# A change to a kernel

A Trainium2 kernel in raw Bass. Each change is traced through the code before it is run; then its result is given, and at the end why.

## The inputs

From the reference program:

~~~python
D_MODEL = 1024
BATCH = 1
SEQ = 256
DEPTH = 4
DEC_BATCH = 8
DEC_SEQ = 4
PAST_LEN = 2048
PAGE_SIZE = 128
N_MIXERS = 3
N_RWKV = (DEPTH + 2) // 3
N_GDN = (DEPTH + 1) // 3
N_HGRN = DEPTH // 3
N_VRES = N_RWKV - 1
RWKV_N = 64
RWKV_H = D_MODEL // RWKV_N
DECAY_LORA = 64
AAA_LORA = 64
MV_LORA = 32
GATE_LORA = 128
RWKV_LNX_EPS = 64e-5
GDN_H = 8
GDN_DK = 128
GDN_DV = 128
GDN_CONV = 4
GDN_CHUNK = 64
GDN_QK = GDN_H * GDN_DK
GDN_VD = GDN_H * GDN_DV
GDN_CONV_DIM = 2 * GDN_QK + GDN_VD
GDN_IN = GDN_CONV_DIM + GDN_VD + 2 * GDN_H
HGRN_DK = 128
HGRN_H = D_MODEL // HGRN_DK
HGRN_DV = D_MODEL // HGRN_H
HGRN_CHUNK = 32
HGRN_FK = HGRN_H * HGRN_DK
HGRN_VD = HGRN_H * HGRN_DV
HGRN_IN = 2 * HGRN_FK + 2 * HGRN_VD
D_FF = 2816
FFN_CONV = 3
NORM_EPS = 1e-6
L2_EPS = 1e-6
kernel_name = 'hybrid_rwkv7_gdn_hgrn2_convffn_step'
~~~

The reference program's inputs, by name, type and shape:

~~~text
x_prompt: float32 [1, 256, 1024]
x_sample: float32 [8, 4, 1024]
state_rwkv_shift: float32 [2, 8, 1024]
state_rwkv_wkv: float32 [2, 8, 16, 64, 64]
state_gdn_conv: float32 [1, 8, 3, 3072]
state_gdn_S: float32 [1, 8, 8, 128, 128]
state_hgrn_S: float32 [1, 8, 8, 128, 128]
state_ffn_conv: float32 [4, 8, 2, 5632]
norm_mix_pre: float32 [4, 1024]
norm_mix_post: float32 [4, 1024]
norm_ffn_pre: float32 [4, 1024]
norm_ffn_post: float32 [4, 1024]
rwkv_mix: float32 [2, 6, 1024]
rwkv_w_rkv: float32 [2, 3, 1024, 1024]
rwkv_w0: float32 [2, 1024]
rwkv_w1: float32 [2, 1024, 64]
rwkv_w2: float32 [2, 64, 1024]
rwkv_a0: float32 [2, 1024]
rwkv_a1: float32 [2, 1024, 64]
rwkv_a2: float32 [2, 64, 1024]
rwkv_v0: float32 [1, 1024]
rwkv_v1: float32 [1, 1024, 32]
rwkv_v2: float32 [1, 32, 1024]
rwkv_g1: float32 [2, 1024, 128]
rwkv_g2: float32 [2, 128, 1024]
rwkv_k_k: float32 [2, 1024]
rwkv_k_a: float32 [2, 1024]
rwkv_r_k: float32 [2, 16, 64]
rwkv_lnx_w: float32 [2, 1024]
rwkv_lnx_b: float32 [2, 1024]
rwkv_w_o: float32 [2, 1024, 1024]
gdn_w_in: float32 [1, 1024, 4112]
gdn_conv_w: float32 [1, 4, 3072]
gdn_a_log: float32 [1, 8]
gdn_dt_bias: float32 [1, 8]
gdn_norm_w: float32 [1, 128]
gdn_w_o: float32 [1, 1024, 1024]
hgrn_w_in: float32 [1, 1024, 4096]
hgrn_lb: float32 [4, 1024]
hgrn_norm_w: float32 [1, 128]
hgrn_w_o: float32 [1, 1024, 1024]
ffn_w_up: float32 [4, 1024, 5632]
ffn_conv_w: float32 [4, 3, 5632]
ffn_w_down: float32 [4, 2816, 1024]
~~~

## The kernel

This version passes the check below. Parts that the changes do not touch are left out, as marked.

~~~python
from contextlib import ExitStack
import concourse.bass as bass
from concourse import mybir
F32 = mybir.dt.float32
F32R = mybir.dt.float32r
U32 = mybir.dt.uint32
ALU = mybir.AluOpType
ACT = mybir.ActivationFunctionType
AX_X = mybir.AxisListType.X
P = 128
D = 1024
KC = D // P
NPR = 256
NB = 8
NT = 4
NS = NB * NT
T = NPR + NS
# ... lines 18 to 26 left out
CH = 64
NCH = NPR // CH
CH_LEVELS = 6
# ... lines 30 to 69 left out
def build(nc, A, OUT):
    ctx = ExitStack()
    with ctx:
        def sb(name, shape, dt=F32):
            return ctx.enter_context(nc.sbuf_tensor(name, shape, dt))
        plan = weight_plan()
        sems = {}
        def sem(name):
            if name not in sems:
                sems[name] = ctx.enter_context(nc.semaphore(name))
            return sems[name]
# ... lines 81 to 97 left out
        ysb = sb("ysb", [P, 2, 512])
# ... lines 99 to 101 left out
        ident = sb("ident", [P, P])
        ones = sb("ones", [P, P])
        bones = sb("bones", [P, P])
        mark_cell = sb("mark_cell", [P, 1])
        low = sb("low", [P, LEVELS, P])
# ... lines 107 to 112 stand in the diff
        below32 = sb("below32", [P, NS])
        rows4 = sb("rows4", [P, NB])
        seg64 = sb("seg64", [P, T])
        hmask = sb("hmask", [P, CH_LEVELS, CH // 2])
# ... lines 117 to 140 left out
        bk = [bank[0][:, :], bank[1][:, :]] + [wide[i // 2][:, (i % 2) * 512:(i % 2 + 1) * 512] for i in range(6)]
        hist = flat("A7")[:, 0:704].rearrange("p (b r) -> p b r", b=NB)
        last = flat("A7")[:, 704:704 + 792].rearrange("p (b r) -> p b r", b=NB + 1)
        g16 = tm[0:16, :, :].rearrange("p a b -> p (a b)")[:, 9 * P:9 * P + 3 * T].rearrange("p (q t) -> p q t", q=3)
        X, H, SQ = act3("X"), act3("H"), act3("SQ")
        S = [act3(f"A{i}") for i in range(9)]
        AR = flat("A4", 2).rearrange("p (q c t) -> p q c t", q=2, c=KC)
        same = rs[:, :, 0:P]
        def heads64(ap):
            return ap.rearrange("p (c t) -> p c t", c=KC)
        HALF = (slice(0, 64), slice(64, 128))
        QUARTER = ((slice(0, 32), slice(32, 64)), (slice(64, 96), slice(96, 128)))
        Z = flat("H", 3)
        LT = [heads64(Z[:, i * 512:(i + 1) * 512]) for i in range(2)]
        TF = [heads64(Z[:, 1024 + i * 512:1536 + i * 512]) for i in range(2)]
        TT = [heads64(Z[:, 2048 + i * 512:2560 + i * 512]) for i in range(NCH)]
        KAR = [Z[:, 4096 + i * 1024:5120 + i * 1024].rearrange("p (c q t) -> p c q t", c=KC, q=2) for i in range(2)]
        sLTL = Z[:, 6144:6400].rearrange("p (q m t) -> p q m t", q=2, m=4)
        sMN = Z[:, 6400:6656].rearrange("p (m q t) -> p m q t", m=4, q=2)
        sNRB = Z[:, 6656:6784].rearrange("p (m t) -> p m t", m=4)
        sE = Z[:, 6784:6912].rearrange("p (m t) -> p m t", m=4)
# ... lines 162 to 168 stand in the diff
        state_stage = US
        sVK = rs[:, :, :].rearrange("p a b -> p (a b)").rearrange("p (q m v) -> p q m v", q=2, m=4)
        sB = nu[:, 0, :].rearrange("p (m v) -> p m v", m=4)
# ... lines 172 to 182 left out
        gQK = [heads64(Z[:, 3072 + g * 512:3584 + g * 512]) for g in range(2)]
        gKd = [Z[:, 4096 + n * 512:4608 + n * 512].rearrange("p (m k) -> p m k", m=4) for n in range(NCH)]
        hQK = Z[:, 6144:6400].rearrange("p (b t) -> p b t", b=2)
        hOS = Z[:, 6528:6656]
# ... lines 187 to 197 left out
        KQG = flat("A6", 2).rearrange("p (q h t) -> p q h t", q=2, h=8)
# ... lines 199 to 202 left out
        FOUR = QUARTER[0] + QUARTER[1]
        def chunk(n):
            return slice(n * CH, n * CH + CH)
        def halves(ap, h, which):
            return ap.rearrange("p (b i t) -> p b i t", i=2, t=h)[:, :, which, :]
        def all_halves(ap, h, which):
            return ap.rearrange("p c (b i t) -> p c b i t", i=2, t=h)[:, :, :, which, :]
# ... lines 210 to 233 left out
        filled = {"scalar": sem("filled_for_scalar"), "vector": sem("filled_for_vector")}
        drained = {"scalar": sem("drained_by_scalar"), "vector": sem("drained_by_vector")}
        landed = [sem(f"weights_landed{i}") for i in range(RING)]
        slab_used = sem("slab_used")
        told = {}
        seen = {}
        def signal(name):
            told[name] = told.get(name, 0) + 1
            return sem(name)
        def after(eng, name, n=1):
# ... lines 244 to 352 left out
        def _(pe):
            state = {"slab": 0, "lin": 0, "spare": 0}
            def slab():
# ... lines 356 to 546 left out
            def invert64(j, r, between):
                B_ = S[1]
                for g in range(2):
                    n = 2 * r + g
                    for q in range(2):
                        b = spare() if q else 2 + g
                        pe.wait_ge(*freed(b))
                        for c in range(KC):
                            for hh, rows in enumerate(HALF):
# ... lines 556 to 559 left out
                        result("vector", b)
                    unit(between)
                levels64([TT[2 * r], TT[2 * r + 1]], [("inverse", j, 2 * r), ("inverse", j, 2 * r + 1)], between, True)
            def unit(between):
# ... lines 564 to 572 stand in the diff
                        if l == 1:
                            pe.wait_ge(sem("inverse_begun"), after(pe, "inverse_begun"))
                        else:
# ... lines 576 to 599 stand in the diff
                        kt[g] = mark[names_[g]] = result("vector", b)
                        unit(between)
                        if not woven:
                            unit(between)
# ... lines 604 to 680 left out
            def woven(emit, n):
# ... lines 682 to 694 left out
                        last_mm["mm"] = nc.tensor.matmul(bk[b][TOK[hh], c * 64:c * 64 + 64], B_[rows, c, chunk(n)],
                                                         AR[rows, 1, c, chunk(n)], start=True, stop=True)
# ... lines 697 to 706 left out
                            last_mm["mm"] = nc.tensor.matmul(
                                bk[b][TOK[hh], i * P:(i + 1) * P].rearrange("p (q t) -> p q t", q=2), K_[rows, c, chunk(n)],
                                AR[rows, :, c, chunk(n)], start=True, stop=True)
# ... lines 710 to 718 left out
                            last_mm["mm"] = nc.tensor.matmul(bk[b][TOK[hh], c * 64:c * 64 + 64], src[rows, c, chunk(n)],
                                                             ident[rows, rows], start=True, stop=True)
# ... lines 721 to 734 left out
                        last_mm["mm"] = nc.tensor.matmul(bk[4][rows, c * 64:c * 64 + 64], KAR[n % 2][rows, c, 0, :], Vt[rows, c, :],
                                                         start=(n == 0 or c == 0), stop=(n == 0))
# ... lines 737 to 744 left out
                            last_mm["mm"] = nc.tensor.matmul(bk[4][TOK[hh], c * 64:c * 64 + 64], AR[rows, 0, c, chunk(n)], s0[rows, c, :],
                                                             start=False, stop=(c == KC - 1))
# ... lines 747 to 754 left out
                            last_mm["mm"] = nc.tensor.matmul(bk[5][rows, c * 64:c * 64 + 64], s0[rows, c, :], AR[rows, 1, c, chunk(n)],
                                                             start=(c == 0), stop=False)
# ... lines 757 to 764 left out
                        last_mm["mm"] = nc.tensor.matmul(bk[4][rows, c * 64:c * 64 + 64], TT[n][rows, c, :], RS[rows, c, :],
                                                         start=True, stop=True)
# ... lines 767 to 779 left out
                        last_mm["mm"] = nc.tensor.matmul(bk[b][HALF[hh], c * 64:c * 64 + 64], Bt[rows, c, :], US[rows, c, :],
                                                         start=False, stop=True)
# ... lines 782 to 796 left out
                        last_mm["mm"] = nc.tensor.matmul(bk[5][HALF[hh], c * 64:c * 64 + 64], US[rows, c, :], NRB[n % 2][rows, c, :],
                                                         start=False, stop=(n == 0 or c == KC - 1))
# ... lines 799 to 813 left out
                                last_mm["mm"] = nc.tensor.matmul(bk[b][TOKQ[hh][p], o * P + m * 32:o * P + m * 32 + 32],
                                                                 (w, a, w)[o], (a, w, r)[o], start=True, stop=True)
# ... lines 816 to 825 left out
                            last_mm["mm"] = nc.tensor.matmul(
                                bk[b][TOKQ[hh][p], m * 64:m * 64 + 64].rearrange("p (q t) -> p q t", q=2), K_[rows, c, NPR:T],
                                AR[rows, :, c, NPR:T], start=True, stop=True)
# ... lines 829 to 839 left out
                                last_mm["mm"] = nc.tensor.matmul(bk[b][TOKQ[hh][p], q * 256 + m * 64:q * 256 + m * 64 + 64],
                                                                 which[q][rows, 2 * m + p, NPR:T], ident[rows, rows],
                                                                 start=True, stop=True)
# ... lines 843 to 852 left out
                            last_mm["mm"] = nc.tensor.matmul(bk[b][rows, m * 32:m * 32 + 32], sLTL[rows, 0, m, :], sT0[rows, 1, m, :],
                                                             start=True, stop=True)
# ... lines 855 to 864 left out
                            last_mm["mm"] = nc.tensor.matmul(bk[b][rows, m * 32:m * 32 + 32], sE[rows, m, :], sT0[rows, 0, m, :],
                                                             start=True, stop=True)
# ... lines 867 to 879 left out
                            last_mm["mm"] = nc.tensor.matmul(bk[b][HALF[hh], i * 64:i * 64 + 64], sin[p][rows, i * 64:i * 64 + 64],
                                                             ident[rows, rows], start=True, stop=True)
# ... lines 882 to 905 left out
                            last_mm["mm"] = nc.tensor.matmul(
                                bk[bs[p]][rows, 0:64].rearrange("p (q t) -> p q t", q=2)[:, :, i * NT:(i + 1) * NT],
                                sst[rows, p, i * 64:i * 64 + 64], AR[rows, :, c, NPR + i * NT:NPR + (i + 1) * NT],
                                start=False, stop=(i == NB - 1))
# ... lines 910 to 969 left out
                            last_mm["mm"] = nc.tensor.matmul(bk[b][TOK[hh], i * 64:i * 64 + 64], sst[rows, p, i * 64:i * 64 + 64],
                                                             ident[rows, rows], start=True, stop=True)
# ... lines 972 to 1016 left out
            def gate_parameters():
                pe.wait_ge(sem("decay_ready"), after(pe, "decay_ready"))
                pe.wait_ge(*freed(6))
                for q in range(2):
                    src = g16[:, 2 * q, :]
# ... lines 1022 to 1102 left out
            def gdn_values(n):
                V = S[2]
# ... lines 1105 to 1113 left out
            def gdn_chain(n):
                KG, QG = KQG[:, 0], KQG[:, 1]
# ... lines 1116 to 1230 left out
            def gdn_sample_heads(hb):
                V = S[2]
# ... lines 1233 to 1339 left out
            def hgrn_sample_begin():
                V, KD = S[4], S[6]
# ... lines 1342 to 1351 left out
            def hgrn_chain():
                V, KD, QG = S[4], S[6], S[5]
# ... lines 1354 to 1484 left out
        def _(act):
            n_taken = {"n": 0}
            def take():
                n_taken["n"] += 1
                return n_taken["n"]
# ... lines 1490 to 1493 left out
            def log_and_exp():
                nc.scalar.preload_act_table_set("natural_log_exp_and_others")
# ... lines 1496 to 1510 left out
            def psb():
                return bk[act_bank[n_taken["n"] - 1]]
# ... lines 1513 to 1635 left out
            def rwkv(j):
# ... lines 1637 to 1669 left out
                for c in range(KC):
                    ins = fn(S[2][:, c, :], S[1][:, c, :], ACT.Identity, bias=omka[:, j, c:c + 1], scale=pcol("k_a", j, c))
# ... lines 1672 to 1817 left out
            def gdn():
# ... lines 1819 to 1833 left out
                dst = (S[1], S[4], S[2])
                def qkv(n):
# ... lines 1836 to 1838 left out
                    ins = two_part(d[:, 0:NPR], d[:, NPR:T].rearrange("p (b t) -> p b t", b=NB), cv[:, 0:NPR],
# ... lines 1840 to 1901 left out
            def gate_decays():
# ... lines 1903 to 1908 left out
                for i in range(4):
                    v = psb()[FOUR[i], 128:160].rearrange("p (q a b e) -> p q a b e", q=2, a=2, b=2)
                    fn(gsam[FOUR[i], 0, :], v[:, 0, 0, :, i], ACT.Copy)
                    ins = fn(gsam[FOUR[i], 1, :], v[:, 1, 1, :, i], ACT.Copy)
                ins.then_inc(drained["scalar"], 1)
# ... lines 1914 to 1942 left out
            def gdn_chain(n):
# ... lines 1944 to 1952 left out
                if n == NCH - 1:
                    act.wait_ge(drained["vector"], mark["gsample_o", 1] + 1)
                    fn(Z[:, 1024:1280].rearrange("p (c t) -> p c t", c=KC), S[5][:, :, NPR:T], ACT.Square).then_inc(signal("square_ready"), 1)
                    mark["gsquare", NCH] = told["square_ready"]
                fn(Z[:, 0:512].rearrange("p (c t) -> p c t", c=KC), S[5][:, :, chunk(n)], ACT.Square).then_inc(signal("square_ready"), 1)
# ... lines 1958 to 1985 left out
            def hgrn():
                n0 = plan.index(("hin", 4))
                pre_norm(n0)
                dst = (S[1], S[0], S[8], S[4])
# ... lines 1990 to 1994 left out
                    act.wait_ge(sem("distance_exp"), told["distance_exp"])
                for slab in range(16):
                    for c in (2 * slab, 2 * slab + 1):
# ... lines 1998 to 2008 stand in the diff
                        act.wait_ge(sem("exp_cumulated"), told["exp_cumulated"])
                    if slab == 11:
                        act.wait_ge(sem("to_end_ready"), after(act, "to_end_ready"))
                        fn(S[6], S[6], ACT.Exp).then_inc(signal("exp_to_end"), 1)
                        act.wait_ge(sem("exp_to_end"), told["exp_to_end"])
                    if 9 <= slab <= 14:
                        away(slab - 8)
                    if slab == 14:
                        fn(S[8], S[8], ACT.Silu).then_inc(signal("gate_ready"), 1)
                        act.wait_ge(sem("gate_ready"), told["gate_ready"])
                        log_and_exp()
# ... lines 2020 to 2086 left out
            def rows_in(n, r0, src):
                act.dma_start(stage[r0:r0 + src.shape[0], n * P:(n + 1) * P], src).then_inc(sem("params_landed"), 16)
# ... lines 2089 to 2158 left out
        def _(dve):
            V = nc.vector
            n_taken = {"n": 0}
            def take():
                n_taken["n"] += 1
                return n_taken["n"]
            def psb():
                return bk[vec_bank[n_taken["n"] - 1]]
            def stt(out, a, s, b, o0=ALU.mult, o1=ALU.mult):
                return V.scalar_tensor_tensor(out=out, in0=a, scalar=s, in1=b, op0=o0, op1=o1)
            def tt(out, a, b, op=ALU.mult):
                return V.tensor_tensor(out, a, b, op)
            def ts(out, a, s1, s2=None, o0=ALU.mult, o1=None):
                if s2 is None:
                    return V.tensor_scalar(out, a, s1, None, o0)
                return V.tensor_scalar(out, a, s1, s2, o0, o1)
            def bc(ap, shape):
                return ap.to_broadcast(list(shape))
            def pre_norm(kind, i, name):
                dve.wait_ge(sem("rstd_ready"), after(dve, "rstd_ready"))
                for c in range(KC):
                    ins = stt(H[:, c, :], X[:, c, :], pcol(kind, i, c), rstd[:, :])
# ... lines 2181 to 2197 left out
            def split_lo(n):
                dve.wait_ge(sem("hi_ready"), after(dve, "hi_ready"))
                raw = ring[:, n % RING, 0:slab_size(n)]
                tt(w_lo[:, n % RING, 0:slab_size(n)], raw, w_hi[:, hi_slot(n), 0:slab_size(n)],
                   ALU.subtract).then_inc(signal("lo_ready"), 1)
# ... lines 2203 to 2206 left out
                    dve.wait_ge(sem("vector_chain"), told["vector_chain"])
                    tt(X[:, c, :], X[:, c, :], scratch[:, c, :], ALU.add).then_inc(signal("x_ready"), 1)
                dve.wait_ge(sem("x_ready"), told["x_ready"])
            def conv(n_in, n_out, width, coef, name):
# ... lines 2211 to 2214 left out
                dve.wait_ge(sem("vector_chain"), told["vector_chain"])
                for j in range(1, width):
                    ins = stt(o[:, 0:n], e[:, j:j + n], coef(j), o[:, 0:n], ALU.mult, ALU.add)
                    if j < width - 1:
                        ins.then_inc(signal("vector_chain"), 1)
                        dve.wait_ge(sem("vector_chain"), told["vector_chain"])
# ... lines 2221 to 2266 left out
            def rwkv(j):
# ... lines 2268 to 2274 left out
                dve.wait_ge(sem("vector_chain"), told["vector_chain"])
# ... lines 2276 to 2310 left out
                for c in range(KC):
                    ins = stt(H[:, c, :], S[4][:, c, :], pcol("k_k", j, c), S[7][:, c, :])
                ins.then_inc(signal("vector_chain"), 1)
# ... lines 2314 to 2316 left out
                dve.wait_ge(sem("vector_chain"), told["vector_chain"])
                stt(B, B, -1.0, H).then_inc(signal("keys_made"), 1)
                if not j:
                    dve.wait_ge(sem("masks_ready"), after(dve, "masks_ready"))
                for c in range(KC):
                    if c == 2:
                        split_lo(slabs[8])
                    ins = V.tensor_tensor_scan(S[7][:, c, :], seg64[:, :], S[6][:, c, :], 0.0, ALU.mult, ALU.add)
                ins.then_inc(signal("vector_chain"), 1)
# ... lines 2326 to 2352 left out
                for m in range(1, 4):
                    split_lo(plan.index(("rwo", j, m)))
                post_norm("mix_post", 3 * j)
            def over(mask, n, m):
                return mask[:, None, :].to_broadcast([P, n, m])
            def invert64(r, between):
                for g in range(2):
                    n = 2 * r + g
# ... lines 2361 to 2394 stand in the diff
                            next(between, None)
                for _ in between:
                    pass
# ... lines 2398 to 2430 left out
            def bonus(j):
                for n in range(NCH + 1):
# ... lines 2433 to 2437 left out
                    tt(x, x, over_time("lnx_b", j, w), ALU.add).then_inc(signal("bonus_made"), 1)
                    yield
                dve.wait_ge(sem("bonus_made"), told["bonus_made"])
            def post(j, n):
# ... lines 2442 to 2444 left out
                stt(o, psb()[:, 0:w].rearrange("p (c t) -> p c t", c=KC), -1.0 / 64, o, ALU.mult, ALU.add).then_inc(drained["vector"], 1)
# ... lines 2446 to 2454 left out
                tt(o, o, S[7][:, :, columns(n)], ALU.add).then_inc(signal("vector_chain"), 1)
# ... lines 2456 to 2462 left out
            def prepare(n):
                dve.wait_ge(filled["vector"], take())
                tt(NRB[n % 2], heads64(psb()), over(mask64[:, 1, :], KC, CH)).then_inc(drained["vector"], 1)
                dve.wait_ge(drained["vector"], n_taken["n"])
                yield
                for half in range(2):
                    dve.wait_ge(filled["vector"], take())
                    tt(KAR[n % 2][:, 4 * half:4 * half + 4].rearrange("p c q t -> p c (q t)"),
                       psb().rearrange("p (c t) -> p c t", c=4),
                       mask64[:, 0:2, :].rearrange("p q t -> p (q t)")[:, None, :].to_broadcast([P, 4, P])).then_inc(
# ... lines 2473 to 2478 left out
            def chain(n):
# ... lines 2480 to 2488 left out
                if n:
                    tt(s1, s0, heads64(psb()), ALU.add).then_inc(drained["vector"], 1)
# ... lines 2491 to 2557 left out
            def gdn():
# ... lines 2559 to 2563 left out
                for n in range(GT):
# ... lines 2565 to 2568 left out
                    if n == 0:
                        stt(g16[:, 1, :], g16[:, 1, :], 0.0, g16[:, 2, :], ALU.max, ALU.add).then_inc(signal("vector_chain"), 1)
                        dve.wait_ge(sem("vector_chain"), told["vector_chain"])
                        ts(g16[:, 1, :], g16[:, 1, :], gpar[:, 2:3]).then_inc(signal("vector_chain"), 1)
                        dve.wait_ge(sem("vector_chain"), told["vector_chain"])
                        V.tensor_tensor_scan(g16[:, 2, :], seg64[0:16, :], g16[:, 1, :], 0.0, ALU.mult, ALU.add).then_inc(signal("decay_ready"), 1)
# ... lines 2575 to 2583 left out
                Q, K, EG, QG = S[1], S[4], S[6], S[7]
# ... lines 2585 to 2588 left out
                tt(hD2, hD, over(mask32[:, 6, :], 2, NS)).then_inc(signal("vector_chain"), 1)
# ... lines 2590 to 2611 left out
            def exponents():
                dve.wait_ge(drained["scalar"], mark["gate_copied"])
                for i in range(2):
                    dve.wait_ge(filled["vector"], take())
                    for q in range(2):
                        m = 2 * i + q
                        for g in range(2):
                            d = gD[g].rearrange("p (n m t) -> p n m t", n=2, m=4)[:, :, m, :]
                            ins = tt(d, psb()[:, q * NPR + g * P:q * NPR + (g + 1) * P].rearrange("p (n t) -> p n t", n=2),
                                     gparam[:, 1, 2 * g:2 * g + 2, m:m + 1].to_broadcast([P, 2, 64]), ALU.subtract)
                    ins.then_inc(drained["vector"], 1)
# ... lines 2623 to 2629 left out
                tt(hD, hD, over(below32[:, :], 2, NS), ALU.min).then_inc(signal("exponents_ready"), 1)
# ... lines 2631 to 2636 left out
            def masks(hb, q):
# ... lines 2638 to 2641 left out
                src = KQG[:, q, 4 * hb:4 * hb + 4, NPR:T].rearrange("p i (n t) -> p i n t", n=NB)
                V.tensor_copy(masked[q][:, :, 0:252].rearrange("p i (n s) -> p i n s", n=NB - 1)[:, :, :, 0:NT], src[:, :, 0:NB - 1, :])
                V.tensor_copy(masked[q][:, :, 252:256], src[:, :, NB - 1, :]).then_inc(signal("masked_ready"), 1)
                dve.wait_ge(sem("masked_ready"), told["masked_ready"])
            def gdn_invert(between):
                for g in range(2):
                    dve.wait_ge(filled["vector"], take())
                    tt(flat64(LT[g]), psb(), gD[g]).then_inc(drained["vector"], 1)
                    dve.wait_ge(filled["vector"], take())
                    dve.wait_ge(drained["vector"], n_taken["n"] - 1)
                    tt(LT[g], LT[g], gparam[:, 2, 2 * g:2 * g + 2, :].rearrange("p n m -> p (n m)")[:, :, None].to_broadcast(
                        [P, KC, CH])).then_inc(signal("gram_ready"), 1)
                    tt(flat64(gQK[g]), psb(), gD[g]).then_inc(drained["vector"], 1)
                    dve.wait_ge(drained["vector"], n_taken["n"])
# ... lines 2656 to 2669 stand in the diff
                return ap.rearrange("p c t -> p (c t)")
            def gdn_first_fill():
                yield from gdn_sample_begin()
# ... lines 2673 to 2694 left out
            def gdn_chain(n):
# ... lines 2696 to 2706 left out
                for hh in range(2):
# ... lines 2708 to 2710 left out
                    if n:
                        tt(d, d, u, ALU.add).then_inc(drained["vector"], 1)
# ... lines 2713 to 2729 left out
            def gdn_post(n):
# ... lines 2731 to 2734 left out
                tt(o, o, Z[:, a:a + w].rearrange("p (c t) -> p c t", c=KC)).then_inc(signal("post_free"), 1)
# ... lines 2736 to 2739 left out
            def gdn_sample_begin():
# ... lines 2741 to 2744 left out
                for i in range(4):
                    ins = tt(hQK[FOUR[i], :, 32 * i:32 * i + 32], psb()[FOUR[i], 64:128].rearrange("p (b t) -> p b t", b=2), hD[FOUR[i]])
                ins.then_inc(drained["vector"], 1)
# ... lines 2748 to 2756 left out
                tt(hT0[:, 0], hLT, over(mask32[:, 2, :], 2, NS)).then_inc(signal("vector_chain"), 1)
                dve.wait_ge(filled["vector"], take())
                tt(hT0[:, 1], psb()[:, 0:64].rearrange("p (b t) -> p b t", b=2), over(mask32[:, 3, :], 2, NS)).then_inc(drained["vector"], 1)
# ... lines 2760 to 2762 left out
                tt(t, t, over(mask32[:, 5, :], 4, NS), ALU.add).then_inc(signal("sample_begun"), 1)
# ... lines 2764 to 2766 left out
                tt(hE, psb()[:, 0:64].rearrange("p (b t) -> p b t", b=2), over(mask32[:, 4, :], 2, NS)).then_inc(drained["vector"], 1)
# ... lines 2768 to 2770 left out
                tt(hTT, psb()[:, 0:64].rearrange("p (b t) -> p b t", b=2), hT0[:, 0], ALU.add).then_inc(drained["vector"], 1)
                dve.wait_ge(drained["vector"], n_taken["n"])
                yield
            def gdn_sample_heads(hb):
# ... lines 2775 to 2786 left out
                for half in range(2):
                    for i in range(4):
# ... lines 2789 to 2793 left out
                        tt(d, d, psb(), ALU.add).then_inc(drained["vector"], 1)
# ... lines 2795 to 2801 left out
            def hgrn():
                n0 = plan.index(("hin", 4))
                split_lo(n0)
                dve.wait_ge(sem("rstd_ready"), after(dve, "rstd_ready"))
                split_tiles(lambda c: stt(H[:, c, :], X[:, c, :], pcol("mix_pre", 2, c), rstd[:, :]), H, "A7", "H", "h_split")
                for slab in range(1, 6):
                    split_lo(n0 + slab)
                Q, F, K, G, QG, KD = S[0], S[1], S[2], S[3], S[5], S[6]
                dve.wait_ge(drained["scalar"], mark["hin", 7] + 1)
                for c in range(KC):
                    ins = ts(F[:, c, :], F[:, c, :], lb[:, 5, c:c + 1], lb[:, 4, c:c + 1], ALU.mult, ALU.add)
                ins.then_inc(signal("vector_chain"), 1)
# ... lines 2814 to 2826 stand in the diff
                    tt(hAT[g], heads64(psb()), over(mask64[:, 3, :], KC, CH)).then_inc(drained["vector"], 1)
                    dve.wait_ge(drained["vector"], n_taken["n"])
                dve.wait_ge(filled["vector"], take())
                tt(hATS, psb()[:, 0:64].rearrange("p (b t) -> p b t", b=2), over(mask32[:, 5, :], 2, NS)).then_inc(drained["vector"], 1)
                dve.wait_ge(drained["vector"], n_taken["n"])
                dve.wait_ge(sem("exp_cumulated"), after(dve, "exp_cumulated"))
                V.tensor_copy(dec64, QG[:, :, CH - 1:NPR:CH])
# ... lines 2834 to 2837 left out
                split_lo(n0 + 11)
                for l in range(1, CH_LEVELS + 1):
                    level_operands(l)
                    if l + 11 < 16:
                        split_lo(n0 + l + 11)
# ... lines 2843 to 2851 left out
                for i in range(4):
                    ins = V.tensor_copy(hAO[FOUR[i], :, 32 * i:32 * i + 32], hATS[FOUR[i], :, :])
                ins.then_inc(signal("sample_scores"), 1)
                dve.wait_ge(sem("sample_scores"), told["sample_scores"])
                for hb in range(2):
                    dve.wait_ge(sem("masks_clear"), after(dve, "masks_clear"))
                    src = QG[:, 4 * hb:4 * hb + 4, NPR:T].rearrange("p i (n t) -> p i n t", n=NB)
                    V.tensor_copy(hmasked[hb][:, :, 0:252].rearrange("p i (n s) -> p i n s", n=NB - 1)[:, :, :, 0:NT], src[:, :, 0:NB - 1, :])
                    V.tensor_copy(hmasked[hb][:, :, 252:256], src[:, :, NB - 1, :]).then_inc(signal("masked_ready"), 1)
# ... lines 2861 to 2896 left out
            def level_scores(l):
# ... lines 2898 to 2900 left out
                for g in range(2):
                    d = psb()[:, g * 256:(g + 1) * 256].rearrange("p (c b t) -> p c b t", c=KC, t=h)
                    ins = V.copy_predicated(all_halves(hAT[g], h, 1), m, d)
                ins.then_inc(drained["vector"], 1)
                dve.wait_ge(drained["vector"], n_taken["n"])
                if l <= 2:
                    dve.wait_ge(filled["vector"], take())
                    m = hmask32[:, l - 1, :].bitcast(U32).rearrange("p (b t) -> p b t", t=h)[:, None, :, :].to_broadcast([P, 2, 16 // h, h])
                    V.copy_predicated(all_halves(hATS, h, 1), m, psb()[:, 0:32].rearrange("p (c b t) -> p c b t", c=2, t=h)).then_inc(drained["vector"], 1)
# ... lines 2910 to 3005 left out
            ts(lb[:, 5, :], lb[:, 4, :], -1.0, 1.0, ALU.mult, ALU.add).then_inc(signal("vector_chain"), 1)
            dve.wait_ge(sem("vector_chain"), told["vector_chain"])
            for j in range(2):
                ins = ts(omka[:, j, :], pv[:, 2, (3 * 2 + j) * 8:(3 * 2 + j) * 8 + 8], -1.0, 1.0, ALU.mult, ALU.add)
            ins.then_inc(signal("vector_chain"), 1)
# ... lines 3011 to 3020 left out
        def _(pool):
            G = nc.gpsimd
# ... lines 3023 to 3030 left out
            G.memset(ident[:, :], 0.0).then_inc(signal("gpsimd_chain"), 1)
# ... lines 3032 to 3043 left out
            G.tensor_copy(same[:, 0, :], ident[:, :]).then_inc(signal("gpsimd_chain"), 1)
# ... lines 3045 to 3074 left out
            def copied(dst, src):
                G.tensor_copy(dst, src).then_inc(signal("gpsimd_chain"), 1)
                pool.wait_ge(sem("gpsimd_chain"), told["gpsimd_chain"])
            for rows in HALF:
                copied(low64[rows, :, :], low[rows, 0:CH_LEVELS, rows])
                copied(mask64[rows, 0:2, :], mask4[rows, :, rows])
                for l in range(CH_LEVELS):
                    copied(hmask[rows, l, :].rearrange("p (b t) -> p b t", t=1 << l), halves(upp[rows, l, rows], 1 << l, 1))
                copied(mask64[rows, 2, :], upp[rows, 0, rows])
                copied(mask64[rows, 3, :], ident[rows, rows])
            for rows in QUARTER[0] + QUARTER[1]:
                for l in range(2):
                    copied(hmask32[rows, l, :].rearrange("p (b t) -> p b t", t=1 << l), halves(upp[rows, l, rows], 1 << l, 1))
                copied(mask32[rows, 2, :], upp[rows, 0, rows])
                copied(mask32[rows, 3:5, :], low[rows, 0:2, rows])
                copied(mask32[rows, 5, :], ident[rows, rows])
            for dst, src in ((below, mask64[:, 1, :]), (below32, mask32[:, 1, :])):
                G.tensor_scalar(dst[:, :], src, 1.0, 1e30, ALU.subtract, ALU.mult).then_inc(signal("gpsimd_chain"), 1)
                pool.wait_ge(sem("gpsimd_chain"), told["gpsimd_chain"])
            G.memset(seg64[:, :], 1.0).then_inc(signal("gpsimd_chain"), 1)
            pool.wait_ge(sem("gpsimd_chain"), told["gpsimd_chain"])
            G.memset(seg64[:, 0:NPR:CH], 0.0).then_inc(signal("gpsimd_chain"), 1)
# ... lines 3097 to 3102 stand in the diff
                lead = FW - 1
                load_hist(A["state_ffn_conv"][i])
                history(lead, 88, i, [(("up", i, p, half), q, half * 2 + q, half * FC + 2 * p + q,
                                       ("value_conv", "gate_conv")[half])
                                      for p in range(FPAIR) for half in range(2) for q in range(2)])
            def load_hist(src):
                sample_free()
                pool.dma_start(sraw[0:src.shape[1] * src.shape[2] // P, :].rearrange("r (b f) -> r b f", b=NB),
                               src.rearrange("b w (c f) -> (w c) b f", f=P)).then_inc(sem("hist_landed"), 16)
# ... lines 3112 to 3120 left out
            def history(lead, rows, layer, tiles):
                pool.wait_ge(drained["scalar"], mark["hist", layer] + 1)
                last_use[0] = filled["scalar"], mark["hist", layer] + 1
                for n in range(4):
                    ins = G.memset(buf(n, lead)[:, 0:lead], 0.0)
                ins.then_inc(signal("gpsimd_chain"), 1)
# ... lines 3127 to 3179 left out
            def mixed_values(j):
# ... lines 3181 to 3186 left out
                G.tensor_tensor(S[3], S[3], S[4], ALU.add).then_inc(signal("v_mixed"), 1)
# ... lines 3188 to 3299 left out
def kernel(**inputs):
# ... lines 3301 to 3304 left out
    arrays, ins, outs = {}, {}, {}
    for name in _INS:
        a = _np.ascontiguousarray(inputs[name])
        arrays[f"in_{name}"] = a
        ins[name] = nc.dram_tensor(f"in_{name}", a.shape, mybir.dt.from_np(a.dtype), kind="ExternalInput").ap()
    for name, shape in _OUTS:
        outs[name] = nc.dram_tensor(f"out_{name}", shape, F32, kind="ExternalOutput").ap()
    ins["v_first"] = nc.dram_tensor("v_first", (D, T), F32, kind="Internal").ap()
# ... lines 3313 to 3315 left out
~~~

## The check

Each version is built for the chip and then run in the instruction-level simulator with its race detector on. The run must end, and the outputs must be finite and agree with the reference within bounds. A version can fail by a data race, a semaphore race, a deadlock, NaN or inf, wrong values, a read of memory that it has not written, or a refusal by the build. The simulator fills memory that was never written with NaN and refuses most reads of bytes that still belong to an earlier tile. The race detector takes semaphore waits and drains, with what follows from them, as order. Queue order serves between TensorE's matmuls and transposes, except in the row-tile case below; on another engine it does not order a compute instruction's write after an earlier compute instruction's read, whatever the distance. It also counts as data races, when nothing orders them, two engines on one PSUM bank and 32-partition quadrant, reads included; two matmuls from different row tiles of one tiling mode into one bank and quadrant; and two Pool instructions in which different Q7 cores both read or both write the same 16 partitions, the cores being counted from each operand's start partition. A wait on an engine's compute instruction covers its earlier compute instructions. Most reads of SBUF or PSUM bytes last written under another tensor's name are refused, padding included.

## Change 1, to the kernel above

~~~diff
--- before.py
+++ after.py
@@ -107,6 +107,9 @@
         upp = sb("upp", [P, LEVELS, P])
         mask4 = sb("mask4", [P, 2, P])
         low64 = sb("low64", [P, CH_LEVELS, CH])
+        low32 = sb("low32", [P, CH_LEVELS, 32])
+        one32 = sb("one32", [P, 32])
+        upper32 = sb("upper32", [P, 1])
         mask64 = sb("mask64", [P, 4, CH])
         mask32 = sb("mask32", [P, 7, NS])
         below = sb("below", [P, CH])
@@ -162,7 +165,10 @@
         work = ring[:, 2:4, :].rearrange("p a b -> p (a b)")
         VKB = [[heads64(work[:, (3 * i + q) * 512:(3 * i + q + 1) * 512]) for q in range(3)] for i in range(2)]
         NRB = [heads64(work[:, 3072 + i * 512:3584 + i * 512]) for i in range(2)]
-        EL = [heads64(ysb[:, i, :]) for i in range(2)]
+        EL = [heads64(ysb[:, i, 0:256]) for i in range(2)]
+        EH = [heads64(ysb[:, i, 256:512]) for i in range(2)]
+        TF32 = [heads64(Z[:, 1024 + i * 512:1280 + i * 512]) for i in range(2)]
+        TT32 = [heads64(Z[:, 1280 + i * 512:1536 + i * 512]) for i in range(2)]
         tmf = tm[:, :, :].rearrange("p a b -> p (a b)")
         RS, US = heads64(tmf[:, 0:512]), heads64(tmf[:, 512:1024])
         ST = [heads64(tmf[:, 1024 + i * 512:1536 + i * 512]) for i in range(2)]
@@ -564,9 +570,11 @@
                 while next(between, "end") in ("pair", "last"):
                     pass
             def levels64(tt_, names_, between, woven=False):
+                quarters = [(i % 2, rows) for i, rows in enumerate(FOUR)]
                 kt = [0, 0]
                 for l in range(1, CH_LEVELS):
                     h = 1 << l
+                    last = l == CH_LEVELS - 1
                     ke = [0, 0]
                     for g in range(2):
                         b = 2 + g
@@ -576,24 +584,37 @@
                             pe.wait_ge(drained["vector"], kt[g] + 1)
                         pe.wait_ge(*freed(b))
                         for c in range(KC):
-                            for rows in HALF:
-                                mm = nc.tensor.matmul(bk[b][rows, c * 64:c * 64 + 64], LT[g][rows, c, :], TF[g][rows, c, :],
-                                                      start=True, stop=True)
+                            if last:
+                                for i in (0, 2):
+                                    mm = nc.tensor.matmul(bk[b][FOUR[i + 1], c * 32:c * 32 + 32], LT[g][FOUR[i], c, 32:64],
+                                                          TF32[g][FOUR[i], c, :], start=True, stop=True)
+                            else:
+                                for odd, rows in quarters:
+                                    mm = nc.tensor.matmul(bk[b][rows, c * 32:c * 32 + 32], LT[g][rows, c, 32 * odd:32 * odd + 32],
+                                                          TF32[g][rows, c, :], start=True, stop=True)
                         mm.then_inc(filled["vector"], 1)
                         ke[g] = result("vector", b)
                         unit(between)
                     for g in range(2):
-                        b = 2 + g if woven else 4 + g
+                        b = 2 + g
                         pe.wait_ge(drained["vector"], ke[g] + 1)
                         pe.wait_ge(*freed(b))
+                        if last:
+                            for i in (1, 3):
+                                nc.tensor.matmul(bk[b][FOUR[i], 256:512].rearrange("p (c t) -> p c t", c=KC), ident[FOUR[i], FOUR[i]],
+                                                 TT32[g][FOUR[i], :, :], start=True, stop=True)
                         for c in range(KC):
-                            if l < CH_LEVELS - 1:
-                                for rows in HALF:
-                                    nc.tensor.matmul(bk[b][rows, c * 32:c * 32 + 32].rearrange("p (b t) -> p b t", t=h),
-                                                     tt_[g][rows, c, :], halves(EL[g][rows, c, :], h, 0), start=True, stop=True)
-                            for rows in HALF:
-                                mm = nc.tensor.matmul(bk[b][rows, 256 + c * 32:288 + c * 32].rearrange("p (b t) -> p b t", t=h),
-                                                      EL[g][rows, c, :], halves(tt_[g][rows, c, :], h, 1), start=True, stop=True)
+                            if last:
+                                for i in (1, 3):
+                                    mm = nc.tensor.matmul(bk[b][FOUR[i - 1], 256 + c * 32:288 + c * 32], EL[g][FOUR[i], c, :],
+                                                          TT32[g][FOUR[i], c, :], start=True, stop=True)
+                            else:
+                                for odd, rows in quarters:
+                                    nc.tensor.matmul(bk[b][rows, 256 + c * 16:272 + c * 16].rearrange("p (b t) -> p b t", t=h),
+                                                     TT32[g][rows, c, :], halves(EL[g][rows, c, :], h, 0), start=True, stop=True)
+                                for odd, rows in quarters:
+                                    mm = nc.tensor.matmul(bk[b][rows, 384 + c * 16:400 + c * 16].rearrange("p (b t) -> p b t", t=h),
+                                                          EL[g][rows, c, :], halves(TT32[g][rows, c, :], h, 1), start=True, stop=True)
                             if woven and c == 3:
                                 unit(between)
                         mm.then_inc(filled["vector"], 1)
@@ -1998,11 +2019,12 @@
                         evac(dst[slab // 4][:, c % KC, :], f[slab // 4])
                     if slab < 14:
                         split_hi(n0 + slab + 2)
-                    if slab == 7:
-                        log_and_exp()
+                    if slab == 5:
                         act.wait_ge(sem("f_ready"), after(act, "f_ready"))
                         fn(S[1], S[1], ACT.Ln).then_inc(signal("log_f_ready"), 1)
                         act.wait_ge(sem("log_f_ready"), told["log_f_ready"])
+                    if slab == 7:
+                        log_and_exp()
                     if slab == 8:
                         act.wait_ge(sem("cumulated"), after(act, "cumulated"))
                         fn(S[5], S[3], ACT.Exp).then_inc(signal("exp_cumulated"), 1)
@@ -2361,34 +2383,52 @@
                     dve.wait_ge(filled["vector"], take())
                     tt(LT[g], heads64(psb()), over(mask64[:, 0, :], KC, CH)).then_inc(drained["vector"], 1)
                     dve.wait_ge(drained["vector"], n_taken["n"])
-                    tt(TT[n], LT[g], over(mask64[:, 2, :], KC, CH)).then_inc(signal("vector_chain"), 1)
-                    dve.wait_ge(filled["vector"], take())
-                    tt(TF[g], heads64(psb()), over(low64[:, 0, :], KC, CH)).then_inc(drained["vector"], 1)
-                    dve.wait_ge(sem("vector_chain"), told["vector_chain"])
-                    tt(TT[n], TT[n], over(mask64[:, 3, :], KC, CH), ALU.add)
-                    dve.wait_ge(drained["vector"], n_taken["n"])
-                    tt(TF[g], TF[g], over(mask64[:, 3, :], KC, CH), ALU.add).then_inc(signal("inverse_begun"), 1)
-                    dve.wait_ge(sem("inverse_begun"), told["inverse_begun"])
+                    small_inverses(g)
                     next(between, None)
                 levels64([TT[2 * r], TT[2 * r + 1]], between, True)
+            def small_inverses(g):
+                def pieces(dst, other, src, mask):
+                    tt(dst, src[:, :, 0:32], over(mask[:, 0:32], KC, 32))
+                    return tt(other, src[:, :, 32:64], over(mask[:, 32:64], KC, 32))
+                pieces(TT32[g], EL[g], LT[g], mask64[:, 2, :]).then_inc(signal("vector_chain"), 1)
+                dve.wait_ge(filled["vector"], take())
+                pieces(TF32[g], EH[g], heads64(psb()), low64[:, 0, :]).then_inc(drained["vector"], 1)
+                dve.wait_ge(sem("vector_chain"), told["vector_chain"])
+                tt(TT32[g], TT32[g], EL[g], ALU.add).then_inc(signal("vector_chain"), 1)
+                dve.wait_ge(drained["vector"], n_taken["n"])
+                tt(TF32[g], TF32[g], EH[g], ALU.add).then_inc(signal("vector_chain"), 1)
+                dve.wait_ge(sem("vector_chain"), told["vector_chain"] - 1)
+                tt(TT32[g], TT32[g], over(one32[:, :], KC, 32), ALU.add)
+                dve.wait_ge(sem("vector_chain"), told["vector_chain"])
+                tt(TF32[g], TF32[g], over(one32[:, :], KC, 32), ALU.add).then_inc(signal("inverse_begun"), 1)
+                dve.wait_ge(sem("inverse_begun"), told["inverse_begun"])
             def levels64(tt_, between, woven=False):
                 for l in range(1, CH_LEVELS):
                     h = 1 << l
+                    last = l == CH_LEVELS - 1
                     for g in range(2):
                         dve.wait_ge(filled["vector"], take())
-                        tt(EL[g], heads64(psb()), over(low64[:, l, :], KC, CH)).then_inc(drained["vector"], 1)
+                        x = heads64(psb()[:, 0:256])
+                        if last:
+                            ins = V.tensor_copy(EL[g], x)
+                        else:
+                            ins = tt(EL[g], x, over(low32[:, l, :], KC, 32))
+                        ins.then_inc(drained["vector"], 1)
                         dve.wait_ge(drained["vector"], n_taken["n"])
                         next(between, None)
                     for g in range(2):
                         if woven:
                             next(between, None)
                         dve.wait_ge(filled["vector"], take())
-                        if l < CH_LEVELS - 1:
-                            t = all_halves(TF[g], h, 0)
-                            tt(t, t, psb()[:, 0:256].rearrange("p (c b t) -> p c b t", c=KC, t=h), ALU.add)
-                        t = all_halves(tt_[g], h, 1)
-                        tt(t, t, psb()[:, 256:512].rearrange("p (c b t) -> p c b t", c=KC, t=h),
-                           ALU.add).then_inc(drained["vector"], 1)
+                        if last:
+                            ts(tt_[g][:, :, 0:32], TT32[g], upper32[:, 0:1])
+                            ins = V.tensor_copy(tt_[g][:, :, 32:64], heads64(psb()[:, 256:512]))
+                        else:
+                            t = all_halves(TF32[g], h, 0)
+                            tt(t, t, psb()[:, 256:384].rearrange("p (c b t) -> p c b t", c=KC, t=h), ALU.add)
+                            t = all_halves(TT32[g], h, 1)
+                            ins = tt(t, t, psb()[:, 384:512].rearrange("p (c b t) -> p c b t", c=KC, t=h), ALU.add)
+                        ins.then_inc(drained["vector"], 1)
                         dve.wait_ge(drained["vector"], n_taken["n"])
                         next(between, None)
                         if not woven:
@@ -2656,14 +2696,7 @@
                     dve.wait_ge(sem("gram_ready"), told["gram_ready"])
                     next(between, None)
                 for g in range(2):
-                    tt(TT[g], LT[g], over(mask64[:, 2, :], KC, CH)).then_inc(signal("vector_chain"), 1)
-                    dve.wait_ge(filled["vector"], take())
-                    tt(TF[g], heads64(psb()), over(low64[:, 0, :], KC, CH)).then_inc(drained["vector"], 1)
-                    dve.wait_ge(sem("vector_chain"), told["vector_chain"])
-                    tt(TT[g], TT[g], over(mask64[:, 3, :], KC, CH), ALU.add)
-                    dve.wait_ge(drained["vector"], n_taken["n"])
-                    tt(TF[g], TF[g], over(mask64[:, 3, :], KC, CH), ALU.add).then_inc(signal("inverse_begun"), 1)
-                    dve.wait_ge(sem("inverse_begun"), told["inverse_begun"])
+                    small_inverses(g)
                     next(between, None)
                 levels64([TT[0], TT[1]], between)
             def flat64(ap):
@@ -2814,13 +2847,16 @@
                 dve.wait_ge(sem("vector_chain"), told["vector_chain"])
                 ts(K, F, -1.0, 1.0, ALU.mult, ALU.add).then_inc(signal("f_ready"), 1)
                 dve.wait_ge(sem("f_ready"), told["f_ready"])
-                for slab in range(6, 10):
-                    split_lo(n0 + slab)
+                split_lo(n0 + 6)
+                split_lo(n0 + 7)
                 dve.wait_ge(sem("log_f_ready"), after(dve, "log_f_ready"))
                 for c in range(KC):
+                    if c == 4:
+                        split_lo(n0 + 8)
                     ins = V.tensor_tensor_scan(G[:, c, :], seg64[:, :], F[:, c, :], 0.0, ALU.mult, ALU.add)
                 ins.then_inc(signal("cumulated"), 1)
                 dve.wait_ge(sem("cumulated"), told["cumulated"])
+                split_lo(n0 + 9)
                 split_lo(n0 + 10)
                 for g in range(2):
                     dve.wait_ge(filled["vector"], take())
@@ -3097,6 +3133,12 @@
             pool.wait_ge(sem("gpsimd_chain"), told["gpsimd_chain"])
             G.memset(seg64[:, NPR:T:NT], 0.0).then_inc(signal("gpsimd_chain"), 1)
             pool.wait_ge(sem("gpsimd_chain"), told["gpsimd_chain"])
+            for i, rows in enumerate(FOUR):
+                odd = i % 2
+                copied(low32[rows, :, :], low64[rows, :, 32 * odd:32 * odd + 32])
+                copied(one32[rows, :], mask64[rows, 3, 32 * odd:32 * odd + 32])
+                G.memset(upper32[rows, :], 1.0 - odd).then_inc(signal("gpsimd_chain"), 1)
+                pool.wait_ge(sem("gpsimd_chain"), told["gpsimd_chain"])
             G.memset(mark_cell[:, :], 1.0).then_inc(signal("masks_ready"), 1)
             pool.wait_ge(sem("masks_ready"), told["masks_ready"])
             def ffn(i):
~~~

### Trace

1. Hunks in order.
 - New SBUF tensors `low32` [P,6,32], `one32` [P,32], `upper32` [P,1]: 768 + 128 + 4 bytes per partition before padding.
 - `EL` shrinks to `ysb[:, i, 0:256]` and `EH` takes 256:512. `TF32` and `TT32` split each old `TF` range in Z (1024..2048).
 - PE `levels64`: 32-row tiles. The last level crosses quadrants, and the second phase always uses bank 2+g.
 - ScalarE hgrn: the `Ln` moves from slab 7 to slab 5, before `log_and_exp`.
 - DVE: `small_inverses` and a new `levels64`, with `gdn_invert` calling the helper.
 - DVE hgrn: `split_lo` of slabs 8 and 9 is moved.
 - Pool: builds the three constants before `masks_ready`.

2. Constants. Does every quadrant receive the right block? For i=0..3, odd=0,1,0,1. `low32[rows]` takes `low64[rows,:,0:32]` or `[32:64]`, the diagonal block. `one32` takes the same piece of `mask64[rows,3]`, copied from `ident[rows, rows]` per half, hence a 32x32 identity. `upper32` is 1,0,1,0. Each write is followed by a `gpsimd_chain` wait, then `masks_ready`. DVE waits for `masks_ready` in rwkv before its scans, so `small_inverses` reads written bytes.

3. Start of `small_inverses(g)`. `LT[:, :, 0:32]*mask[:,0:32]` goes to TT32 and `LT[:, :, 32:64]*mask[:,32:64]` to EL. The level-0 mask lies inside 2x2 blocks, so in each quadrant one product is zero and the sum is the diagonal block. TF32 and EH do the same from PSUM. Adding `one32` completes the start value.

4. Waits there. Let the first `vector_chain` increment give k. DVE waits for k before `TT32 += EL`, which gives k+1. The `drained` wait precedes `TF32 += EH`, which gives k+2. `told - 1` is k+1, exactly the TT32 add; the next wait, k+2, covers the TF32 add. Only DVE is shown adding to `vector_chain`, in order, so no other increment meets it. `inverse_begun` comes last and covers the uncounted TT32 add. PE still waits on it once per g at l=1.

5. Overwrites. Could EL be overwritten while PE reads it from the previous round? PE's last reads of EL[g], TF32[g] and TT32[g] end before the last-level `filled`, which DVE takes. DVE's own last read of TT32 precedes a `drained` increment and wait. EH is read once, and the `inverse_begun` wait closes that. Other users of `ysb` and some of the earlier readers of H in Z are in omitted lines. The old code already wrote LT and TF in that part of H and all of EL's `ysb` range, somewhat later for EL. Those lines are not shown.

6. Level l=1, h=2. Row tile i writes quadrant i, columns c*32, c=0..7, filling 0:256. DVE reads `psb()[:, 0:256]` as [P,8,32] times `low32[:,1]`. In the second phase TF outputs are 256+c*16..272 (256:384) and TT outputs 384..512, each [32,8,2]. DVE views both as 8 x 8 x 2, and `all_halves(TF32)` has 32/4=8 blocks of 2, so shapes agree. At l=4, h=16 there is one block of 16 per c, and both operands get updated, which the last level needs. Each quadrant is written by one row tile only, so there is no row-tile conflict.

7. Last level, l=5, first phase. Row tile 0 writes quadrant 1 and row tile 2 writes quadrant 3: `LT[top, 32:64]`.T @ TF32[top], that is L21 times T11. These quadrants were last written by row tiles 1 and 3; is that ordered? PE waits `kt[g] + 1` and `freed(b)`, so DVE has drained them. DVE copies all 128 partitions of 0:256. Quadrants 0 and 2 hold level 4's first-phase values or a later user's data: written and finite, and `EL` is used only on FOUR[1] and FOUR[3]. The dropped mask would select the whole block, if `low` holds ones. Its fill lines are left out; a negative value there would matter. The start adds LT's and PSUM's masked values to a positive identity, which fits ones.

8. Last level, second phase. After `drained >= ke+1`, row tile 1 writes the identity product into quadrant 1 columns 256:512 (N=256), then `EL[FOUR[1]]`.T @ TT32[FOUR[1]] into quadrant 0. Row tile 3 does the same for quadrants 3 and 2. One row tile per quadrant again. `start=True` clears bits, not data, per the Trainium skill's PSUM page, so successive c columns survive. The increment sits on the final matmul; matmuls complete in order.

9. Result. `tt_[:, :, 0:32]` = TT32 * `upper32`: the diagonal block in even quadrants, zero in odd. `tt_[:, :, 32:64]` = the cross block in even quadrants, TT32 in odd. That is the whole 64x64 transposed inverse, every element of TT[n] being written. The uncounted `ts` is before the counted copy, so consumers waiting on the mark are covered. The pointer scalar and data start in quadrant 0; the fp32 PSUM operand is a single input.

10. Bank change in the non-woven case. Can bank 2+g deadlock? Bank 2's last result is ke[0], already awaited; the next level's first phase awaits kt. DVE takes the same sequence: five levels, two per phase, with `unit` and `next` positions unchanged. No cycle appears. `result("vector", b)` supplies the bank to `psb()`.

11. Hgrn ordering. At slab 5 ScalarE has evacuated slab 5, so lo(5) is done, and it has issued hi(7) before waiting for `f_ready`. DVE's f work waits only for `mark["hin", 7] + 1`, the end of slab 3. It then needs hi(6) and hi(7), both issued before the Ln. lo(8) at c==4 needs hi(8), issued at slab 6, whose evacuation needs lo(6): done. lo(9) needs hi(9) at slab 7, needing lo(7): done. `cumulated` is signalled before lo(9); hi(10) precedes ScalarE's wait for it at slab 8. No cycle. The `Ln` in place on S[1] follows DVE's K read by `f_ready`.

12. Does `Ln` before `log_and_exp` use a wrong table? The ScalarE page says a back-end pass puts a load before every activation that needs one. The `Silu` at slab 14, with the log set preloaded, relies on that too. The cost is time.

13. Names and legality. `last` inside `levels64` is a local and hides the outer `last` only there. Starts at partitions 32, 64 and 96 match tile positions. Growth in SBUF is under 1 KiB padded; the total cannot be formed.

14. Weighing. No fault is found. The riskiest new access is the last level writing quadrants from other row tiles in one bank, closed by `pe.wait_ge(drained["vector"], ke[g] + 1)` and `kt[g] + 1`. Residual doubt is on unseen users of `ysb` and the mask fill. The forecast is a pass.

Verdict before the run: it passes the check (chance of passing: 82 in 100).

### Result

The version passed the check. It also gave the right result on a Trainium2 chip.

## Why change 1 passed

A near version failed with a data race:

~~~text
RaceCondition: Serialization hazard (Pool instruction with Q7 core 0 writing SBUF partitions 32-47 then Pool instruction with Q7 core 2 writing SBUF partitions 32-47): the earlier instruction is Pool instruction #132 and engine Pool is only synchronized with Pool instructions through #126 when the current instruction issues; two Q7 cores both reading, or both writing, the same 16 SBUF partitions at the same time can corrupt data and hang the Pool engine (seen on trn2 hardware). Make the Pool engine wait for the earlier instruction's completion before it issues the current one.
Earlier instruction:
I-30422 :  PL Memset out=[dt.float32@upper32_set+32:[[1, 32], [1, 1]]] mode=Const constant=0 
[cut]
~~~

From that version to this one:

~~~diff
--- before.py
+++ after.py
@@ -3134,10 +3134,10 @@
             G.memset(seg64[:, NPR:T:NT], 0.0).then_inc(signal("gpsimd_chain"), 1)
             pool.wait_ge(sem("gpsimd_chain"), told["gpsimd_chain"])
-            pool.wait_ge(sem("gpsimd_chain"), told["gpsimd_chain"])
             for i, rows in enumerate(FOUR):
                 odd = i % 2
-                G.tensor_copy(low32[rows, :, :], low64[rows, :, 32 * odd:32 * odd + 32])
-                G.tensor_copy(one32[rows, :], mask64[rows, 3, 32 * odd:32 * odd + 32])
-                G.memset(upper32[rows, :], 1.0 - odd)
+                copied(low32[rows, :, :], low64[rows, :, 32 * odd:32 * odd + 32])
+                copied(one32[rows, :], mask64[rows, 3, 32 * odd:32 * odd + 32])
+                G.memset(upper32[rows, :], 1.0 - odd).then_inc(signal("gpsimd_chain"), 1)
+                pool.wait_ge(sem("gpsimd_chain"), told["gpsimd_chain"])
             G.memset(mark_cell[:, :], 1.0).then_inc(signal("masks_ready"), 1)
             pool.wait_ge(sem("masks_ready"), told["masks_ready"])
~~~

The easiest place to break was the new loop on Pool over `FOUR`, where each turn writes at start partitions 0, 32, 64 and 96. The cores are counted from the operand's start partition. In the near version the memset `G.memset(upper32[rows, :], 1.0 - odd)` at start 32 has core 0 writing partitions 32-47. A Pool instruction starting at partition 0 that covers all 128 has core 2 writing that same range. The likely second instruction is `G.memset(mark_cell[:, :], 1.0)`; the message prints only the earlier one. The tensors differ, but the message's rule is about partitions, not bytes.

In this version `copied(...)` increments `gpsimd_chain` and waits after each copy, and the memset carries `.then_inc(signal("gpsimd_chain"), 1)` followed by `pool.wait_ge(sem("gpsimd_chain"), told["gpsimd_chain"])`. Pool therefore knows that each instruction is complete before the next one, of another start, issues. The near version had none of these waits: its message says Pool was synchronized only through #126 while #132 was outstanding. The rule comes from the message; the settled core count applies it.

On TensorE, the last level crosses quadrants, but each bank and quadrant has one row tile per phase, and the `kt[g] + 1` and `ke[g] + 1` waits separate the phases.

The trace in hindsight. The forecast was right. Step 2 decided the Pool part, noting "Each write is followed by a `gpsimd_chain` wait", but used it only for written bytes; the two-core hazard over the same 16 partitions was never tested, and step 14 ranked another access as riskiest.

Step 5's "PE's last reads of EL[g], TF32[g] and TT32[g] end before the last-level `filled`" is to be read as the second-phase `filled`, since the first-phase one precedes the EL and TT32 reads. DVE takes both, so the step holds.

Steps 5, 7 and 11 rested partly on left-out lines: users of `ysb`, the fill of `low`, and `split_hi` order. The run settles those doubts for the check, and the reported chip result was right.

To carry over. When a change adds Pool instructions at start partitions 32, 64 or 96 beside ones starting at 0, check that Pool knows each one complete, by a wait or an explicit drain, before a next one in which a different Q7 core reads the same 16 partitions that it reads, or writes the same 16 partitions that it writes, even where the tensors differ.
